# A change to a kernel

A Trainium2 kernel in Tile. Each change is traced through the code before it is run; then its result is given, and at the end why.

## The inputs

From the reference program:

~~~python
D_MODEL = 2048
BATCH = 1
SEQ = 256
DEPTH = 1
HEAD_DIM = 128
ATTN_HEADS = 8
ATTN_KV_HEADS = 2
ATTN_GROUP = ATTN_HEADS // ATTN_KV_HEADS
WINDOW = 128
ATTN_BLOCK = 128
N_BUCKETS = 32
MAX_DISTANCE = 128
DN_HEADS = 8
DN_KEY_DIM = 128
DN_VAL_DIM = 128
CONV_WIDTH = 5
DN_CHUNK = 64
MIX_WIDTH = ATTN_HEADS * HEAD_DIM + DN_HEADS * DN_VAL_DIM
PEER_HEADS = 8
PEER_NKEYS = 128
PEER_EXPERTS = PEER_NKEYS * PEER_NKEYS
PEER_QDIM = 256
PEER_HALF = PEER_QDIM // 2
PEER_TOPK = 16
PEER_BLOCK = 128
DEEPNORM_ALPHA = (2.0 * DEPTH) ** 0.25
DEEPNORM_BETA = (8.0 * DEPTH) ** -0.25
LN_EPS = 1e-5
RMS_EPS = 1e-6
SPLIT_SIZES = (ATTN_HEADS * HEAD_DIM, ATTN_KV_HEADS * HEAD_DIM, ATTN_KV_HEADS * HEAD_DIM,
               DN_HEADS * DN_KEY_DIM, DN_HEADS * DN_KEY_DIM, DN_HEADS * DN_VAL_DIM, DN_HEADS * DN_VAL_DIM,
               2 * DN_HEADS, 2 * DN_HEADS)
IN_WIDTH = int(sum(SPLIT_SIZES))
SPLIT_POINTS = tuple(int(c) for c in np.cumsum(SPLIT_SIZES)[:-1])
def setup_inputs(seed: int = 0) -> dict:
    key = jax.random.key(seed)
    ks = jax.random.split(key, 17)
    f32 = jnp.float32
    nrm = lambda k, shape, scale: jax.random.normal(k, shape, f32) * scale
    x = nrm(ks[0], (BATCH, SEQ, D_MODEL), 1.0)
    w_in = nrm(ks[1], (DEPTH, D_MODEL, IN_WIDTH), D_MODEL ** -0.5)
    conv_w = nrm(ks[2], (DEPTH, CONV_WIDTH, CONV_CH), CONV_WIDTH ** -0.5)
    a_log = jnp.log(jax.random.uniform(ks[3], (DEPTH, 2, DN_HEADS), f32, 1.0, 16.0))
    dt = jnp.exp(jax.random.uniform(ks[4], (DEPTH, 2, DN_HEADS), f32, math.log(1e-3), math.log(1e-1)))
    dt_bias = dt + jnp.log(-jnp.expm1(-dt))
    dn_norm_w = 1.0 + nrm(ks[5], (DEPTH, DN_VAL_DIM), 0.02)
    attn_sink = nrm(ks[6], (DEPTH, ATTN_HEADS), 0.5)
    rel_bias = nrm(ks[7], (N_BUCKETS, ATTN_HEADS), 0.5)
    w_out = nrm(ks[8], (DEPTH, MIX_WIDTH, D_MODEL), MIX_WIDTH ** -0.5 * DEEPNORM_BETA)
    ln1_g = 1.0 + nrm(ks[9], (DEPTH, D_MODEL), 0.02)
    ln1_b = nrm(ks[10], (DEPTH, D_MODEL), 0.02)
    peer_wq = nrm(ks[11], (DEPTH, D_MODEL, PEER_HEADS * PEER_QDIM), D_MODEL ** -0.5)
    peer_keys = nrm(ks[12], (DEPTH, 2, PEER_NKEYS, PEER_HALF), PEER_HALF ** -0.5)
    peer_u = nrm(ks[13], (DEPTH, PEER_EXPERTS, D_MODEL), D_MODEL ** -0.5)
    peer_v = nrm(ks[14], (DEPTH, PEER_EXPERTS, D_MODEL), DEEPNORM_BETA * PEER_HEADS ** -0.5)
    ln2_g = 1.0 + nrm(ks[15], (DEPTH, D_MODEL), 0.02)
    ln2_b = nrm(ks[16], (DEPTH, D_MODEL), 0.02)
    return {"x": x, "w_in": w_in, "conv_w": conv_w, "a_log": a_log, "dt_bias": dt_bias,
            "dn_norm_w": dn_norm_w, "attn_sink": attn_sink, "rel_bias": rel_bias, "w_out": w_out,
            "ln1_g": ln1_g, "ln1_b": ln1_b, "peer_wq": peer_wq, "peer_keys": peer_keys,
            "peer_u": peer_u, "peer_v": peer_v, "ln2_g": ln2_g, "ln2_b": ln2_b}
def setup_inputs(seed=0):
    import zlib
    import numpy as np
    out = dict(_drawn_inputs(seed))
    spreads = {}
    factors = {'dn_norm_w': 7.108, 'attn_sink': 41.436, 'ln2_g': 7.541, 'ln2_b': 7.966, 'rel_bias': 4.424}
    for name, (base, spread) in spreads.items():
        noise = np.random.default_rng([zlib.crc32(name.encode()), seed]).standard_normal(out[name].shape)
        drawn = base * np.exp(spread * noise) if base else spread * noise
        out[name] = __import__('jax').numpy.asarray(drawn.astype(out[name].dtype))
    for name, factor in factors.items():
        out[name] = (out[name] * factor).astype(out[name].dtype)
    return out
~~~

## The kernel

This version passes the check below. Parts that the changes do not touch are left out, as marked.

~~~python
from collections import deque
from contextlib import ExitStack
import numpy as np
import concourse.bass as bass
from concourse import mybir
F32 = mybir.dt.float32
F32R = mybir.dt.float32r
BF16 = mybir.dt.bfloat16
F16 = mybir.dt.float16
U32 = mybir.dt.uint32
I32 = mybir.dt.int32
AF = mybir.ActivationFunctionType
ALU = mybir.AluOpType
AX = mybir.AxisListType
PSUM = bass.MemoryType.PSUM
DRAM = bass.MemoryType.DRAM
P = 128
T = 256
TB = 2
D = 2048
KT = 16
AH = 8
KVH = 2
DH = 8
ALPHA = 2.0 ** 0.25
# ... lines 26 to 30 left out
NJ = 128
JH = 64
AHEAD = 200
ORDER = [0, 1, 4, 5, 2, 6, 7, 3]
LAST = {3: 0, 6: 4, 7: 7}
GROUP = 8
XP = [(0, 1), (1, 3), (4, 4), (8, 4), (12, 4)]
WAV = [(0, 1), (1, 3), (4, 3), (7, 3), (10, 3), (13, 3)]
WARM = 12
WARM1 = 10
UP = 2
DECAYS = {(1, 1): (2, 3), (2, 1): (3, 4), (3, 1): (4, 5), (3, 4): (5, 6), (4, 1): (6, 8)}
EXPS = {(2, 4): (2, 4), (4, 4): (4, 8)}
# ... lines 44 to 53 stand in the diff
    nc = tc.nc
    show = dbg or (lambda *_: None)
    ctx = ExitStack()
    with ctx:
        base = ctx.enter_context(tc.tile_pool(name="base", bufs=1))
        stm = ctx.enter_context(tc.tile_pool(name="stm", bufs=2))
        sml = ctx.enter_context(tc.tile_pool(name="sml", bufs=2))
        psum = ctx.enter_context(tc.tile_pool(name="psum", bufs=4, space=PSUM))
        dram = ctx.enter_context(tc.tile_pool(name="dram", bufs=1, space=DRAM))
        def gps():
            t = psum.tile([P, 512], F32, tag="g", name="gps", bufs=2)
            return t
        turn = [False, 0]
        def fps():
            turn[1] += turn[0]
            return (gps, sps)[turn[1] % 2]()
        def cps():
            t = psum.tile([P, 512], F32, tag="c", name="cps", bufs=4)
            return t
        def sps():
            t = psum.tile([P, 512], F32, tag="s", name="sps", bufs=2)
            return t
        def row(src):
            return bass.AP(tensor=src.tensor, offset=src.offset, ap=[[0, P], [1, D]])
        share = [128]
        depth = [stm, 4]
        def stream(src, w=512, into=None):
            n = src.shape[1]
            raw = stm.tile([P, 1024], F32, tag="raw", name="raw", bufs=3)
            nc.sync.dma_start(raw[:, :n], src)
            parts = []
            for c in range(0, n, w):
                if into:
                    hi, lo = (t[:, c // w] for t in into)
                else:
                    hi = depth[0].tile([P, 512], F32R, tag="hi", name="hi", bufs=depth[1])
                    lo = depth[0].tile([P, 512], F32R, tag="lo", name="lo", bufs=depth[1])
                m = w - share[0]
                with tc.high_priority(offset=AHEAD):
                    nc.scalar.activation(hi[:, :w], raw[:, c:c + w], AF.Copy)
                    nc.vector.tensor_sub(lo[:, :m], raw[:, c:c + m], hi[:, :m].bitcast(F32))
                    if m < w:
                        nc.gpsimd.tensor_sub(lo[:, m:w], raw[:, c + m:c + w], hi[:, m:w].bitcast(F32))
                parts.append((hi, lo))
            return parts
        def stationary(src):
            for half in range(2):
                parts = stream(src[half])
                for k in range(8):
                    hi, lo = parts[k // 4]
                    c = slice(k % 4 * P, k % 4 * P + P)
                    yield half * 8 + k, hi[:, c], lo[:, c]
        def block(src, m2):
            ps = fps()
            for kt, hi, lo in stationary(src):
                big = lambda s, e: nc.tensor.matmul(ps, hi, m2[:, kt].rearrange("p a t -> p (a t)"), start=s, stop=e)
                small = lambda: nc.tensor.matmul(ps[:, :T], lo, m2[:, kt, 0], start=False, stop=False)
# ... lines 111 to 117 left out
        def pieces(src, m2):
            ps = fps()
            for kt, hi, lo in stationary(src):
                for i, (w, s) in enumerate(((hi, 0), (hi, 1), (lo, 0))):
# ... lines 122 to 126 left out
        def narrow(src, m2):
            gen = pieces(src, m2)
            while True:
                try:
                    next(gen)
                except StopIteration as e:
                    return e.value
        def w_out_mms(acc, parts, p, first, last, tbs=(0, 1)):
            for c, (hi, lo) in enumerate(parts):
                for tb in tbs:
                    r = slice(tb * P, tb * P + P)
                    for j, (n, w) in enumerate(((0, hi), (0, lo), (1, hi))):
                        nc.tensor.matmul(acc[tb], mix2[:, p * 2 + c, n, r], w, start=first and c + j == 0,
                                         stop=last and c == 1 and j == 2)
        def w_out_quarter(q, acc):
            for p in ORDER:
                w_out_mms(acc, stream(a["w_out"][q, p]), p, p == ORDER[0], p == ORDER[-1])
                yield
        def gather(ps, out):
            tmp = uw.tile([P, T], F32, tag="tmp", name="tmp")
            nc.scalar.activation(tmp, ps[:, T:], AF.Copy)
# ... lines 148 to 169 left out
        V = nc.vector
        G = nc.gpsimd
        with tc.tile_pool(name="mixp", bufs=1) as mixp:
            mix2 = mixp.tile([P, KT, 2, T], F32R)
            with tc.tile_pool(name="fc", bufs=1) as fc, tc.tile_pool(name="fw", bufs=2) as fw:
# ... lines 175 to 177 left out
                def load_x(k, n):
                    raw = big("xr").rearrange("p (k u) t -> p k (u t)", u=2)[:, :n]
# ... lines 180 to 194 left out
                for m, (k0, n) in enumerate(WAV):
                    if m < len(XP):
                        split_x(*xs[m])
                    parts = stream(a["w_av"][:, k0 * 288:(k0 + n) * 288], 288)
# ... lines 199 to 217 left out
                cut = np.cumsum([0, 16, 16, 2 * P, 120, 3 * P, 1, AH])
                part = [cst[:, i:j] for i, j in zip(cut[:-1], cut[1:])]
# ... lines 220 to 224 left out
                ones = fw.tile([P, P], F32, tag="c2", name="ones", bufs=5)
# ... lines 226 to 293 left out
                split = lambda x: x.rearrange("p (b t) -> p b t", b=TB)
# ... lines 295 to 358 left out
                def substitute(h0):
                    hs = slice(h0, h0 + GROUP)
                    n = GROUP * 16
                    rows = lambda t: t[:n].rearrange("p m i -> p (m i)")
# ... lines 363 to 382 left out
                def chain(h):
                    kq, rv, brk = kqs[:, h], rvs[:, h], brks[:, h]
                    lt = lm[:, h]
                    flat = lambda t: t.rearrange("p m i -> p (m i)")
                    quad = lambda t: t.rearrange("p (m i) -> p m i", m=4)
                    def flip(x):
                        pt = cps()
# ... lines 390 to 392 left out
                    def off(x, li):
                        pp = cps()
# ... lines 395 to 519 left out
                def attend(h, qa):
# ... lines 521 to 552 left out
                    pt = fw.tile([P, 2, T], F32, tag="pt", name="pt", bufs=1)
# ... lines 554 to 618 left out
                def pairs():
                    for h in range(0, DH, 2):
                        for _ in zip(chain(h), chain(h + 1)):
# ... lines 622 to 627 left out
                def attention():
                    qa = yield from query_block(0)
                    for h in range(AH):
                        gen = attend(h, qa)
                        next(gen)
                        yield
                        if h + 1 < AH:
                            qa = yield from query_block(h + 1)
                        for _ in gen:
                            yield
                for k, _ in enumerate(attention()):
# ... lines 639 to 641 left out
                    if k == 6 * AH - 4:
                        accs = [[gps(), gps()]]
                        first = w_out_quarter(0, accs[0])
                    if 6 * AH - 4 <= k < 6 * AH - 1:
                        pump(first, 2)
                for _ in chains:
                    pass
                pump(first, 8)
            show("mix2", mix2.bitcast(F32))
            with tc.tile_pool(name="lnp", bufs=1) as lnp:
                hx = lnp.tile([P, TB, D], F32)
# ... lines 653 to 656 left out
                accs += [[cps(), cps()], [cps(), cps()], [sps(), sps()]]
                st = [lnp.tile([P, 4, 6], F32, name=f"st{tb}") for tb in range(TB)]
                h2 = mpool.tile([P, KT, 2, T], F32R, tag="m2", name="h2")
                def drain(tb, q):
                    c = slice(q * 512, q * 512 + 512)
                    V.scalar_tensor_tensor(hx[:, tb, c], hx[:, tb, c], ALPHA, accs[q][tb], op0=ALU.mult, op1=ALU.add)
# ... lines 663 to 668 left out
                def norm1(tb):
                    if tb:
                        pw = sps()
# ... lines 672 to 674 left out
                    rs, nb, _ = scales(st[tb])
                    for q in range(4):
                        y = hx[:, tb, q * 512:q * 512 + 512]
                        nc.scalar.activation(y, y, AF.Identity, scale=rs, bias=nb)
                        pth = cps()
# ... lines 680 to 683 left out
                        for k in range(4):
                            kt = q * 4 + k
                            V.tensor_scalar(ht[:, k], pv4[:, k], gb1[:, 0, kt:kt + 1], gb1[:, 1, kt:kt + 1],
                                            op0=ALU.mult, op1=ALU.add)
# ... lines 688 to 691 left out
                for _ in w_out_quarter(1, accs[1]):
                    pass
                drains(0)
                held = {}
                for n, _ in enumerate(w_out_quarter(2, accs[2])):
                    if n >= 8 - HOLD:
                        held[ORDER[len(held)]] = hold(ORDER[len(held)])
                drains(1)
                for tb in range(TB):
                    for n, p in enumerate(ORDER):
                        if p not in held:
                            held[p] = hold(p)
                        w_out_mms(accs[3], held[p], p, n == 0, n == 7, (tb,))
                    if tb == 0:
                        drains(2)
                    drain(tb, 3)
                    norm1(tb)
# ... lines 709 to 722 stand in the diff
        jt = up.tile([P, T], F16)
        gp = up.tile([P, 2, T], F16)
        twin = up.tile([P, P, 2], F16)
# ... lines 726 to 736 stand in the diff
        uw = rctx.enter_context(tc.tile_pool(name="uwr", bufs=2))
# ... lines 738 to 743 stand in the diff
            qt = rt.tile([P, T], F32, tag="qt", name="qt", bufs=3)
            nc.scalar.activation(qt, narrow(a["wq"][h * 2 + part], h2), AF.Copy)
            return h, part, qt
        def score(h, part, qt):
            if part == 0:
                scs[h] = [cps(), None]
            pss = scs[h][0]
            for tb in range(TB):
                nc.tensor.matmul(pss[:, (tb * 2 + part) * P:(tb * 2 + part + 1) * P], qt[:, tb * P:tb * P + P],
                                 keys[:, part], start=True, stop=True)
            if part == 1:
                sc = rt.tile([P, TB, 2, P], F32, tag="sc", name="sc", bufs=8)
                nc.scalar.activation(sc.rearrange("p a b c -> p (a b c)"), pss, AF.Copy)
                scs[h][1] = sc
        def top16(src, val, idx, w):
            V.max(val[:, 0:8], src)
            V.max_index(idx[:, 0:8], val[:, 0:8], src)
            V.match_replace(w, val[:, 0:8], src, -3.0e38)
            V.max(val[:, 8:16], w)
            V.max_index(idx[:, 8:16], val[:, 8:16], w)
        def route(h):
            sc = scs[h][1]
            for tb in range(TB):
                sv = rt.tile([P, 2, 16], F32, tag="sv", name="sv")
                si = rt.tile([P, 2, 16], U32, tag="si", name="si")
                w = rt.tile([P, 256], F32, tag="w", name="w")
                for part in range(2):
                    top16(sc[:, tb, part], sv[:, part], si[:, part], w[:, :P])
                yield
                cd = rt.tile([P, 16, 16], F32, tag="cd", name="cd")
                V.tensor_add(cd, sv[:, 0, :, None].to_broadcast([P, 16, 16]),
                             sv[:, 1, None, :].to_broadcast([P, 16, 16]))
                ti = rt.tile([P, 3, 16], U32, tag="ti", name="ti")
                top16(cd.rearrange("p a b -> p (a b)"), rout[tb][2][:, h], ti[:, 0], w)
                V.tensor_single_scalar(ti[:, 1], ti[:, 0], 4, op=ALU.logical_shift_right)
                V.tensor_single_scalar(ti[:, 2], ti[:, 0], 15, op=ALU.bitwise_and)
                ab = rt.tile([P, 2, 16], F16, tag="ab", name="ab")
                V.tensor_copy(ab, ti[:, 1:3])
                sf = rt.tile([P, 2, 16], F16, tag="sf", name="sf")
                V.tensor_copy(sf, si)
                yield
                oh = rt.tile([P, 2, 16, 16], F16, tag="oh", name="oh")
                for part in range(2):
                    V.tensor_tensor(oh[:, part], ab[:, part, :, None].to_broadcast([P, 16, 16]), iota16,
                                    op=ALU.is_equal)
                    V.tensor_tensor(oh[:, part], oh[:, part], sf[:, part, None, :].to_broadcast([P, 16, 16]),
                                    op=ALU.mult)
                    V.tensor_reduce(rout[tb][part][:, h], oh[:, part], axis=AX.X, op=ALU.add)
                yield
        def gates(tb):
            gv = rout[tb][2]
            b8 = lambda x: x.to_broadcast([P, 8, 16])
            top = rt.tile([P, 8, 1], F32, tag="top", name="top")
            V.tensor_copy(top, gv[:, :, 0:1])
            V.tensor_tensor(gv, gv, b8(top), op=ALU.subtract)
            nc.scalar.activation(gv, gv, AF.Exp)
            sm = rt.tile([P, 8], F32, tag="sm", name="sm")
            V.tensor_reduce(sm, gv, axis=AX.X, op=ALU.add)
            V.reciprocal(sm, sm)
            V.tensor_tensor(gv, gv, b8(sm[:, :, None]), op=ALU.mult)
# ... lines 804 to 806 left out
            pr = cps()
            for n in range(3):
                nc.tensor.transpose(pr[:, n * P:n * P + P], rout[tb][n].rearrange("p h s -> p (h s)"), ident)
            r = slice(tb * P, tb * P + P)
# ... lines 811 to 814 left out
            V.scalar_tensor_tensor(gp[:, 1, r], pg, GATE, gp[:, 0, r], op0=ALU.mult, op1=ALU.subtract)
        pair = lambda x, n: x.rearrange("p (g u) -> p g u", u=2)[:, :, None, :].to_broadcast([P, 4, n, 2])
        def one_hot(x):
            t = uw.tile([P, 4, P, 2], F16, tag="oa", name="oa", bufs=1)
            V.tensor_tensor(t, twin[:, None].to_broadcast([P, 4, P, 2]), pair(x, P), op=ALU.is_equal)
            return t
        def spread(stage):
            j0 = JH if stage else 0
            for t0 in range(0, T, 8):
                pgm = cps()
                ts = slice(t0, t0 + 8)
                oa = one_hot(it[:, ts])
                gb = uw.tile([P, 3, 4, JH, 2], F16, tag="gb", name="gb")
                ob = gb[:, 2]
                V.tensor_tensor(ob, twin[:, None, j0:j0 + JH].to_broadcast([P, 4, JH, 2]), pair(jt[:, ts], JH),
                                op=ALU.is_equal)
                for n in range(2):
                    V.tensor_tensor(gb[:, n], ob, pair(gp[:, n, ts], JH), op=ALU.mult)
                for t in range(8):
                    for n in range(2):
# ... lines 835 to 841 stand in the diff
                else:
                    V.scalar_tensor_tensor(dst, pvw, 1 / GATE, dst, op0=ALU.mult, op1=ALU.mult)
                yield
        def u_block(j):
            if routing[0]:
                act = narrow(a["u"][j], h2)
            else:
# ... lines 849 to 953 stand in the diff
                with tc.high_priority(offset=AHEAD):
                    nc.scalar.activation(hi, raw[:, c0:c0 + m], AF.Copy)
                    V.tensor_sub(lo, raw[:, c0:c0 + m], hi.bitcast(F32))
# ... lines 957 to 997 stand in the diff
            for h in range(8):
                for part in range(2):
                    q = q_block(h, part)
                    if last:
                        score(*last)
                    last = q
                    yield
            for j in range(NJ):
                u_block(j)
                if j == 0:
                    score(*last)
# ... lines 1009 to 1014 left out
        next(work), next(work), next(work)
        depth[:] = deep, DEEP
        for h in range(8):
            for n, _ in enumerate(route(h)):
                if n != 3:
                    next(work)
        for tb in range(TB):
            gates(tb)
            next(work)
        rctx.close()
        routing[0] = False
        depth[:] = stm, 4
# ... lines 1027 to 1033 stand in the diff
            while n and extra:
                if next(extra[0], True):
                    extra.pop(0)
                else:
# ... lines 1038 to 1091 stand in the diff
            for k in range(2):
                for n in range(2):
                    nc.sync.dma_start(tail[:, n], hnat_d[n * P:n * P + P]) if k == 0 else None
                    yield
                for n in range(2, 4):
                    nc.sync.dma_start(tail[:, n], row(a["ln2" if k else "ln1"][n - 2]))
                    yield
                if k == 0:
                    for n, op in ((2, ALU.mult), (3, ALU.add)):
                        for c in range(0, D, 1024):
                            nc.gpsimd.tensor_tensor(tail[:, 0:2, c:c + 1024], tail[:, 0:2, c:c + 1024],
                                                    tail[:, n:n + 1, c:c + 1024].to_broadcast([P, TB, 1024]), op=op)
                    for _ in range(16):
                        yield
        def finish_columns(tb, k, c0, c1, rs, nb, pool):
            y = tail[:, tb, c0:c1]
            g, b = tail[:, 2, c0:c1], tail[:, 3, c0:c1]
            if pool:
                nc.scalar.activation(y, y, AF.Identity, scale=rs, bias=nb[0])
                nc.gpsimd.tensor_tensor(y, y, g, op=ALU.mult)
                nc.gpsimd.tensor_tensor(y, y, b, op=ALU.add)
            else:
                V.scalar_tensor_tensor(y, y, nb[1], g, op0=ALU.subtract, op1=ALU.mult)
                V.scalar_tensor_tensor(y, y, rs, b, op0=ALU.mult, op1=ALU.add)
            (nc.scalar if k and pool else nc.sync).dma_start(a["out"][tb * P:tb * P + P, c0:c1], y)
        def combine(tb, scale):
            for n in range(4):
                y = tail[:, tb, n * 512:n * 512 + 512]
                if scale is not None:
                    V.scalar_tensor_tensor(y, y, scale, acc[tb][n], op0=ALU.mult, op1=ALU.add)
                yield V.bn_stats(st[tb][:, n], y)
        def finish_rows(tb, k, scale=ALPHA):
            for _ in combine(tb, scale):
                pass
            rs, nb, mu = scales(st[tb])
            for c0, c1, pool in CUTS[k]:
                finish_columns(tb, k, c0, c1, rs, (nb, mu), pool)
        over = up.tile([P, 1], I32, name="over")
# ... lines 1130 to 1136 stand in the diff
                for _ in load_tail():
                    pass
                for tb in range(TB):
                    y = tail[:, tb]
# ... lines 1141 to 1156 stand in the diff
                    for _ in combine(tb, None):
                        pass
# ... lines 1159 to 1174 stand in the diff
    i = np.arange(P)
    r, c = i[:, None], i[None, :]
    f = np.float32
    tri = np.stack([r <= c, r >= c], 1).astype(f)
    neg = np.where(tri > 0, f(0), f(NEG)).astype(f)
    lvl = np.stack([((r // (2 * b) == c // (2 * b)) & (r // b > c // b)).astype(f) for b in (32, 64)]
                   + [(r // 32 == c // 32).astype(f)], 1)
    return tri, neg, lvl
def _bucket():
    oh = np.zeros((33, 511), np.float32)
    for n in range(511):
# ... lines 1186 to 1189 left out
        else:
            k = d if d < 8 else min(15, 8 + sum(d >= t for t in (12, 16, 23, 32, 46, 64, 91)))
# ... lines 1192 to 1196 left out
def layout(inputs):
    import ml_dtypes
    i = {k: np.asarray(v) for k, v in inputs.items()}
    x = i["x"].reshape(T, D)
# ... lines 1201 to 1205 left out
    r = {
# ... lines 1207 to 1213 left out
        "ln1": np.stack([i["ln1_g"].reshape(D), i["ln1_b"].reshape(D)]),
# ... lines 1215 to 1217 left out
        "u": i["peer_u"][0].reshape(P, NJ, 2, KT // 2, P).transpose(1, 2, 4, 3, 0).reshape(NJ, 2, P, 1024),
        "v": i["peer_v"][0],
        "c_strict": np.triu(np.ones((P, P), np.float32), 1),
        "c_col": np.arange(1, P + 1, dtype=np.float32)[:, None],
        "ln2": np.stack([i["ln2_g"].reshape(D), i["ln2_b"].reshape(D)]),
# ... lines 1223 to 1229 left out
    return {k: np.ascontiguousarray(v) for k, v in r.items()}
def kernel(**inputs):
    import concourse.bacc as _bacc
    import concourse.tile as _tile
    from concourse.bass_utils import run_bass_kernel_spmd as _run
    arrays = layout(inputs)
    nc = _bacc.Bacc("TRN2", target_bir_lowering=False, num_devices=1)
    a = {k: nc.dram_tensor(k, v.shape, mybir.dt.from_np(v.dtype), kind="ExternalInput").ap()
         for k, v in arrays.items()}
    a["out"] = nc.dram_tensor("out", (T, D), F32, kind="ExternalOutput").ap()
# ... lines 1240 to 1242 left out
    return r.results[0]["out"].reshape(1, T, D)
~~~

## The check

Each version is built for the chip and then run in the instruction-level simulator with its race detector on. The run must end, and the outputs must be finite and agree with the reference within bounds. A version can fail by a data race, a semaphore race, a deadlock, NaN or inf, wrong values, a read of memory that it has not written, or a refusal by the build. The simulator fills memory that was never written with NaN and refuses most reads of bytes that still belong to an earlier tile. Tile gives a tile its slot at its first write; tiles of one tag take their slots in the order in which the code first writes them, while other ready work may be reordered; a deadlock over slots is found when the kernel is built. The race detector takes semaphore waits and drains, with what follows from them, as order. Queue order serves between TensorE's matmuls and transposes, except in the row-tile case below; on another engine it does not order a compute instruction's write after an earlier compute instruction's read, whatever the distance. It also counts as data races, when nothing orders them, two engines on one PSUM bank and 32-partition quadrant, reads included; two matmuls from different row tiles of one tiling mode into one bank and quadrant; and two Pool instructions in which different Q7 cores both read or both write the same 16 partitions, the cores being counted from each operand's start partition. A wait on an engine's compute instruction covers its earlier compute instructions. Most reads of SBUF or PSUM bytes last written under another tensor's name are refused, padding included.

## Change 1, to the kernel above

~~~diff
--- before.py
+++ after.py
@@ -44,10 +44,14 @@
 DEEP = 8
 LATE = 4
 HOLD = 4
-CAP = 40
 NL = JH * P
-READY = 27
-MIX = 29
+CB = 26
+CX = 14
+CT = CB + 2 * CX
+MIX = 45
+SWITCH = 6
+RAWS = 5
+LATE_X = 7
 CUTS = [[(0, 512, 0), (1024, 1536, 1), (512, 1024, 0), (1536, 2048, 1)],
         [(1664, 2048, 1), (0, 640, 0), (640, 1280, 0), (1280, 1664, 0)]]
 def build(tc, a, dbg=None):
@@ -709,14 +713,13 @@
         show("hnat", hnat_d)
         up = ctx.enter_context(tc.tile_pool(name="up", bufs=1))
         slots = []
-        cell = lambda h, j, tb: slots[1][:, tb, j] if h else slots[0][tb][:, j]
         strict = up.tile([P, P], F32)
         nc.gpsimd.dma_start(strict, a["c_strict"])
         one = up.tile([P, 2], F32)
         V.memset(one, 1.0)
-        totals = up.tile([P, 4], F32)
-        ids = [[[up.tile([P, CAP], U32, name=f"id{n}{h}{tb}") for n in "vw"] for tb in range(TB)] for h in range(2)]
-        rows_d = [[dram.tile([NL + 1, P], F32, name=f"rows{h}{tb}") for tb in range(TB)] for h in range(2)]
+        totals = up.tile([P, 2], F32)
+        ids = [[up.tile([P, CT], U32, name=f"id{n}{h}") for n in "vw"] for h in range(2)]
+        rows_d = [dram.tile([NL + 1, T], F32, name=f"rows{h}") for h in range(2)]
         iota = up.tile([P, P], F16)
         nc.gpsimd.dma_start(iota, a["c_iota"])
         it = up.tile([P, T], F16)
@@ -726,11 +729,6 @@
         V.tensor_copy(twin, iota[:, :, None].to_broadcast([P, P, 2]))
         col = up.tile([P, 1], F32)
         nc.gpsimd.dma_start(col, a["c_col"])
-        zero = up.tile([1, P], F32)
-        V.memset(zero, 0.0)
-        for h in range(2):
-            for tb in range(TB):
-                nc.gpsimd.dma_start(rows_d[h][tb][NL:NL + 1], zero)
         iota16 = iota[:, None, :16].to_broadcast([P, 16, 16])
         rctx = ExitStack()
         deep = rctx.enter_context(tc.tile_pool(name="deep", bufs=1))
@@ -738,6 +736,10 @@
         rt = rctx.enter_context(tc.tile_pool(name="rt", bufs=2))
         keys = rt.tile([P, 2, P], F32, tag="keys", name="keys", bufs=1)
         nc.gpsimd.dma_start(keys, a["keysT"])
+        zero = rt.tile([1, T], F32, tag="zero", name="zero", bufs=1)
+        V.memset(zero, 0.0)
+        for h in range(2):
+            nc.gpsimd.dma_start(rows_d[h][NL:NL + 1], zero)
         rout = [[rt.tile([P, 8, 16], F32, tag=f"r{n}{tb}", name="rout", bufs=1) for n in "ijg"] for tb in range(TB)]
         scs = {}
         def q_block(h, part):
@@ -835,7 +837,7 @@
                         nc.tensor.matmul(pgm[:, t * JH:t * JH + JH], oa[:, t // 2, :, t % 2],
                                          gb[:, n, t // 2, :, t % 2], start=n == 0, stop=n == 1)
                 c = slice(t0 % P, t0 % P + 8)
-                dst = slots[1][:, t0 // P, :, c] if stage else slots[0][t0 // P][:, :, c]
+                dst = slots[stage][:, :, t0 // P, c]
                 pvw = pgm.rearrange("p (t j) -> p j t", t=8)
                 if stage:
                     nc.scalar.activation(dst, pvw, AF.Copy, scale=1 / GATE)
@@ -849,105 +851,137 @@
                 act = uw.tile([P, T], F32, tag="act", name="act")
                 gather(block(a["u"][j], h2), act)
             if j < JH:
-                for tb in range(TB):
-                    nc.scalar.activation(cell(0, j, tb), act[:, tb * P:tb * P + P], AF.Gelu)
+                nc.scalar.activation(slots[0][:, j], act.rearrange("p (b t) -> p b t", b=TB), AF.Gelu)
             else:
                 nc.scalar.activation(act, act, AF.Gelu)
-                both = slots[1][:, :, j - JH]
+                both = slots[1][:, j - JH]
                 (V if light[0] else nc.gpsimd).tensor_tensor(both, both, act.rearrange("p (b t) -> p b t", b=TB),
                                                             op=ALU.mult)
         light = [False]
         routing = [True]
-        def send(h, tb, j0, j1):
-            src = slots[1][:, tb, j0:j1] if h else slots[0][tb][:, j0:j1]
-            nc.gpsimd.dma_start(rows_d[h][tb][:NL].rearrange("(i j) t -> i j t", j=JH)[:, j0:j1], src)
-        def positions(h, tb):
-            used = up.tile([P, JH], F32, tag="used", name="used")
-            for j0 in range(0, JH, 8):
-                src = slots[1][:, tb, j0:j0 + 8] if h else slots[0][tb][:, j0:j0 + 8]
-                V.tensor_reduce(used[:, j0:j0 + 8], src, axis=AX.X, op=ALU.max, apply_absolute_value=True)
-                yield
-            V.tensor_single_scalar(used, used, 0.0, op=ALU.not_equal)
+        def send(h, j0, j1):
+            nc.gpsimd.dma_start(rows_d[h][:NL].rearrange("(i j) t -> i j t", j=JH)[:, j0:j1],
+                                slots[h][:, j0:j1].rearrange("p j b t -> p j (b t)"))
+        def number(h):
+            use = up.tile([P, 4, JH], F32, tag="use", name="use")
+            both, only = use[:, 0], (use[:, 1], use[:, 2])
+            for tb in range(TB):
+                for j0 in range(0, JH, 8):
+                    V.tensor_reduce(only[tb][:, j0:j0 + 8], slots[h][:, j0:j0 + 8, tb], axis=AX.X,
+                                    op=ALU.max, apply_absolute_value=True)
+                    yield
+            pair2 = use[:, 1:3]
+            V.tensor_single_scalar(pair2, pair2, 0.0, op=ALU.not_equal)
+            V.tensor_mul(both, only[0], only[1])
+            V.tensor_tensor(pair2, pair2, use[:, None, 0].to_broadcast([P, TB, JH]), op=ALU.subtract)
+            yield
             pc = sps()
-            nc.tensor.matmul(pc[:JH, 0:2], used, one, start=True, stop=True)
-            cnt = up.tile([JH, 1], F32, tag="cnt", name="cnt")
-            V.tensor_copy(cnt, pc[:JH, 0:1])
+            for c in range(3):
+                nc.tensor.matmul(pc[:JH, 2 * c:2 * c + 2], use[:, c], one, start=True, stop=True)
+            cnt = up.tile([JH, 3], F32, tag="cnt", name="cnt")
+            V.tensor_copy(cnt, pc[:JH, 0:6:2])
+            yield
             pp = sps()
-            nc.tensor.matmul(pp[:, :JH], strict, used, start=True, stop=False)
-            nc.tensor.matmul(pp[:, :JH], cnt.to_broadcast([JH, P]), strict[:JH, :JH], start=False, stop=True)
-            V.tensor_scalar(used, used, 1.0, -4.0 * NL, op0=ALU.subtract, op1=ALU.mult)
-            rank = up.tile([P, 3, JH], U32, tag="rank", name="rank")
-            V.tensor_tensor(rank[:, 0], pp[:, :JH], used, op=ALU.add)
-            pt = sps()
-            nc.tensor.matmul(pt[:, 0:2], cnt.to_broadcast([JH, P]), one[:JH], start=True, stop=True)
-            n = h * 2 + tb
-            V.tensor_copy(totals[:, n:n + 1], pt[:, 0:1])
-            V.tensor_single_scalar(rank[:, 1], rank[:, 0], 127, op=ALU.bitwise_and)
-            V.tensor_single_scalar(rank[:, 2], rank[:, 0], 7, op=ALU.logical_shift_right)
+            for c in range(3):
+                r = pp[:, c * JH:c * JH + JH]
+                nc.tensor.matmul(r, strict, use[:, c], start=True, stop=False)
+                nc.tensor.matmul(r, cnt[:, c:c + 1].to_broadcast([JH, P]), strict[:JH, :JH], start=False, stop=True)
+            for c in range(3):
+                nc.tensor.matmul(pp[:, 256 + 2 * c:258 + 2 * c], cnt[:, c:c + 1].to_broadcast([JH, P]), one[:JH],
+                                 start=True, stop=True)
+            tot = up.tile([P, 3], F32, tag="tot", name="tot")
+            V.tensor_copy(tot, pp[:, 256:262:2])
+            exc = up.tile([P, 3], F32, tag="exc", name="exc")
+            V.tensor_scalar(exc[:, 1:3], tot[:, 1:3], float(CX * P), 0.0, op0=ALU.subtract, op1=ALU.max)
+            V.tensor_tensor(exc[:, 0:1], tot[:, 0:1], exc[:, 1:2], op=ALU.add)
+            V.tensor_tensor(totals[:, h:h + 1], exc[:, 0:1], exc[:, 2:3], op=ALU.add)
+            rank = up.tile([P, 2, JH], U32, tag="rank", name="rank")
+            place = up.tile([P, JH], F32, tag="place", name="place")
+            tmp = use[:, 3]
+            V.tensor_tensor(place, pp[:, 0:JH], both, op=ALU.mult)
+            for c, first in ((1, tot[:, 0:1]), (2, exc[:, 0:1])):
+                base = float((CB + (c - 1) * CX) * P)
+                move = up.tile([P, 1], F32, tag="move", name="move")
+                V.tensor_scalar_add(move, first, -base - CX * P)
+                V.tensor_scalar(tmp, pp[:, c * JH:c * JH + JH], CX * P - 0.5, move, op0=ALU.is_ge, op1=ALU.mult)
+                V.scalar_tensor_tensor(tmp, pp[:, c * JH:c * JH + JH], base, tmp, op0=ALU.add, op1=ALU.add)
+                V.tensor_tensor(tmp, tmp, use[:, c], op=ALU.mult)
+                V.tensor_tensor(place, place, tmp, op=ALU.add)
+            V.tensor_tensor(tmp, use[:, 0], use[:, 1], op=ALU.add)
+            V.tensor_tensor(tmp, tmp, use[:, 2], op=ALU.add)
+            V.tensor_scalar(tmp, tmp, 1.0, -4.0 * NL, op0=ALU.subtract, op1=ALU.mult)
+            V.tensor_tensor(rank[:, 0], place, tmp, op=ALU.add)
+            V.tensor_single_scalar(rank[:, 1], rank[:, 0], 7, op=ALU.logical_shift_right)
+            V.tensor_single_scalar(rank[:, 0], rank[:, 0], 127, op=ALU.bitwise_and)
             part = up.tile([P, 2, JH], F16, tag="part", name="part")
-            V.tensor_copy(part, rank[:, 1:3])
+            V.tensor_copy(part, rank)
             yield
-            got = up.tile([P, 2, CAP], F32, tag="got", name="got")
+            got = up.tile([P, 2, CT], F32, tag="got", name="got")
+            flat = got.rearrange("p n c -> p (n c)")
             for j0 in range(0, JH, 8):
                 js = slice(j0, j0 + 8)
                 oa = one_hot(part[:, 0, js])
-                rc = uw.tile([P, 3, 4, JH, 2], F16, tag="gb", name="rc")[:, :, :, :CAP]
-                V.tensor_tensor(rc[:, 0], twin[:, None, :CAP].to_broadcast([P, 4, CAP, 2]), pair(part[:, 1, js], CAP),
+                rc = uw.tile([P, 3, 4, JH, 2], F16, tag="gb", name="rc")[:, :, :, :CT]
+                V.tensor_tensor(rc[:, 0], twin[:, None, :CT].to_broadcast([P, 4, CT, 2]), pair(part[:, 1, js], CT),
                                 op=ALU.is_equal)
                 V.tensor_scalar_mul(rc[:, 1], rc[:, 0], col)
-                V.tensor_tensor(rc[:, 2], rc[:, 0], pair(iota[:, js], CAP), op=ALU.mult)
+                V.tensor_tensor(rc[:, 2], rc[:, 0], pair(iota[:, js], CT), op=ALU.mult)
+                yield
                 pi = sps()
                 for t in range(8):
-                    nc.tensor.matmul(pi[:, :2 * CAP], oa[:, t // 2, :, t % 2], rc[:, 1:3, t // 2, :, t % 2],
+                    nc.tensor.matmul(pi[:, :2 * CT], oa[:, t // 2, :, t % 2], rc[:, 1:3, t // 2, :, t % 2],
                                      start=t == 0, stop=t == 7)
-                flat = got.rearrange("p n c -> p (n c)")
                 if j0:
-                    V.tensor_add(flat, pi[:, :2 * CAP], flat)
+                    V.tensor_add(flat, pi[:, :2 * CT], flat)
                 else:
-                    V.tensor_copy(flat, pi[:, :2 * CAP])
-                yield
-            none = up.tile([P, CAP], F32, tag="none", name="none")
+                    V.tensor_copy(flat, pi[:, :2 * CT])
+            none = place[:, :CT]
             V.tensor_single_scalar(none, got[:, 0], 0.0, op=ALU.is_equal)
-            V.tensor_scalar(got[:, 1], got[:, 1], 1.0, float(h * JH - P), op0=ALU.mult, op1=ALU.add)
-            w = up.tile([P, CAP], F32, tag="wid", name="wid")
+            V.tensor_scalar_add(got[:, 1], got[:, 1], float(h * JH - P))
+            w = use[:, 0, :CT]
             V.scalar_tensor_tensor(w, got[:, 0], float(P), got[:, 1], op0=ALU.mult, op1=ALU.add)
-            V.tensor_scalar_max(ids[h][tb][0], w, 0.0)
+            V.tensor_scalar(ids[h][0], w, 0.0, float(P * NJ - 1), op0=ALU.max, op1=ALU.min)
             V.scalar_tensor_tensor(w, got[:, 0], float(JH), got[:, 1], op0=ALU.mult, op1=ALU.add)
             V.tensor_scalar_add(w, w, float(P - JH - h * JH))
-            V.scalar_tensor_tensor(ids[h][tb][1], none, float(NL + JH), w, op0=ALU.mult, op1=ALU.add)
+            V.scalar_tensor_tensor(w, none, float(NL + JH), w, op0=ALU.mult, op1=ALU.add)
+            V.tensor_scalar(w, w, 0.0, float(NL), op0=ALU.max, op1=ALU.min)
+            V.tensor_copy(ids[h][1][:, :CB], w[:, :CB])
+            for tb in range(TB):
+                r = slice(CB + tb * CX, CB + tb * CX + CX)
+                V.tensor_scalar(ids[h][1][:, r], w[:, r], 2.0, float(tb), op0=ALU.mult, op1=ALU.add)
             yield
-        sctx = [ctx.enter_context(ExitStack()) for _ in range(2)]
-        slots.append([None, None])
-        for tb in (1, 0):
-            slots[0][tb] = sctx[1 - tb].enter_context(tc.tile_pool(name=f"sp0{tb}", bufs=1, side="right")).tile(
-                [P, JH, P], F32, name=f"slots0{tb}")
+        sctx = ctx.enter_context(ExitStack())
+        slots.append(sctx.enter_context(tc.tile_pool(name="sp0", bufs=1, side="right")).tile(
+            [P, JH, TB, P], F32, name="slots0"))
         acc = [None, None]
         experts = a["v"]
-        def rows_of(w, h, tb, k):
-            t = w["pool"].tile([P, 2, P], F32, tag="w", name="w")
-            for c in range(2):
-                nc.gpsimd.indirect_dma_start(
-                    out=t[:, c], out_offset=None, in_=rows_d[h][tb],
-                    in_offset=bass.IndirectOffsetOnAxis(ap=ids[h][tb][1][:, k * 2 + c:k * 2 + c + 1], axis=0))
+        def fetch_rows(h, c, tbs):
+            n = len(tbs) * P
+            t = vs.tile([P, T], F32, tag="w", name="w", bufs=3)
+            nc.gpsimd.indirect_dma_start(
+                out=t[:, :n], out_offset=None, in_=rows_d[h].rearrange("r (k t) -> (r k) t", t=n),
+                in_offset=bass.IndirectOffsetOnAxis(ap=ids[h][1][:, c:c + 1], axis=0))
             return t
-        def row_parts(w, t, n):
-            wh = w["pool"].tile([P, 2, P], F32R, tag="wh", name="wh")
-            wl = w["pool"].tile([P, 2, P], F32R, tag="wl", name="wl")
+        def row_parts(t, n):
+            wh = vs.tile([P, T], F32R, tag="wh", name="wh", bufs=3)
+            wl = vs.tile([P, T], F32R, tag="wl", name="wl", bufs=3)
             nc.scalar.activation(wh[:, :n], t[:, :n], AF.Copy)
             V.tensor_sub(wl[:, :n], t[:, :n], wh[:, :n].bitcast(F32))
             return wh, wl
-        def fetch(w, h, tb, c):
-            raw = w["pool"].tile([P, D], F32, tag="vraw", name="vraw", bufs=w["raw"])
+        def raw_tile():
+            return vs.tile([P, D], F32, tag="vraw", name="vraw", bufs=RAWS)
+        def fetch(h, c):
+            raw = raw_tile()
             nc.gpsimd.indirect_dma_start(
                 out=raw, out_offset=None, in_=experts,
-                in_offset=bass.IndirectOffsetOnAxis(ap=ids[h][tb][0][:, c:c + 1], axis=0))
+                in_offset=bass.IndirectOffsetOnAxis(ap=ids[h][0][:, c:c + 1], axis=0))
             return raw
-        def halves(w, raw):
-            m = w["cols"]
+        def halves(raw):
+            m = 1024 if deep_v else 512
             for c0 in range(0, D, m):
-                if w["split"]:
-                    hi = w["pool"].tile([P, m], F32R, tag="vhi", name="vhi", bufs=w["split"])
-                    lo = w["pool"].tile([P, m], F32R, tag="vlo", name="vlo", bufs=w["split"])
+                if deep_v:
+                    hi = deep_v[0].tile([P, m], F32R, tag="vhi", name="vhi", bufs=4)
+                    lo = deep_v[0].tile([P, m], F32R, tag="vlo", name="vlo", bufs=4)
                 else:
                     hi = stm.tile([P, m], F32R, tag="hi", name="hi", bufs=4)
                     lo = stm.tile([P, m], F32R, tag="lo", name="lo", bufs=4)
@@ -957,41 +991,42 @@
                 for n in range(m // 512):
                     r = slice(n * 512, n * 512 + 512)
                     yield c0 // 512 + n, hi[:, r], lo[:, r]
-        def add(out, wh, wl, parts, first, last):
+        def add(tbs, wh, wl, parts, first, last):
             for n, hi, lo in parts:
-                for i, (x, y) in enumerate(((wh, hi), (wh, lo), (wl, hi))):
-                    nc.tensor.matmul(out[n], x, y, start=first and i == 0, stop=last and i == 2)
-        kit = [None]
-        def value_sum(h, tb, first, last):
-            n = CAP // 2
-            rows, parts, raws = {}, {}, {}
-            def load(k):
-                if k < n:
+                for k, tb in enumerate(tbs):
+                    c = slice(k * P, k * P + P)
+                    for i, (x, y) in enumerate(((wh, hi), (wh, lo), (wl, hi))):
+                        nc.tensor.matmul(acc[tb][n], x[:, c], y, start=tb in first and i == 0,
+                                         stop=tb in last and i == 2)
+        deep_v = []
+        def value_sum(items):
+            raws, rows, parts = {}, {}, {}
+            def get(c):
+                if c < len(items):
                     with tc.high_priority(offset=AHEAD):
-                        rows[k] = kit[0], rows_of(kit[0], h, tb, k)
-            def cut(k):
-                if k < n:
-                    w, t = rows.pop(k)
-                    parts[k] = row_parts(w, t, 2)
-            def top_up(c):
-                while c < CAP and sum(w is kit[0] for w, _ in raws.values()) < kit[0]["raw"] - 1:
+                        raws[c] = fetch(*items[c][:2])
+            def load(c):
+                if c < len(items):
                     with tc.high_priority(offset=AHEAD):
-                        raws[c] = kit[0], fetch(kit[0], h, tb, c)
-                    c += 1
-                return c
-            upto = top_up(0)
+                        rows[c] = fetch_rows(*items[c])
+            def cut(c):
+                if c < len(items):
+                    parts[c] = row_parts(rows.pop(c), len(items[c][2]) * P)
+            for c in range(RAWS - 1):
+                get(c)
             load(0)
             load(1)
+            cut(0)
             yield
-            cut(0)
-            for c in range(CAP):
-                w, raw = raws.pop(c)
-                upto = top_up(upto)
-                if c % 2 == 0:
-                    cut(c // 2 + 1)
-                    load(c // 2 + 2)
-                wh, wl = parts[c // 2]
-                add(acc[tb], wh[:, c % 2], wl[:, c % 2], halves(w, raw), first and c == 0, last and c == CAP - 1)
+            ever = [min(c for c, x in enumerate(items) if tb in x[2]) for tb in range(TB)]
+            over = [max(c for c, x in enumerate(items) if tb in x[2]) for tb in range(TB)]
+            for c, (h, k, tbs) in enumerate(items):
+                cut(c + 1)
+                load(c + 2)
+                wh, wl = parts.pop(c)
+                add(tbs, wh, wl, halves(raws.pop(c)), [tb for tb in tbs if ever[tb] == c],
+                    [tb for tb in tbs if over[tb] == c])
+                get(c + RAWS - 1)
                 yield
         def blocks():
             last = None
@@ -1027,7 +1062,7 @@
         uctx = ExitStack()
         uw = uctx.enter_context(tc.tile_pool(name="uw", bufs=2))
         sp1 = uctx.enter_context(tc.tile_pool(name="sp1", bufs=1))
-        slots.append(sp1.tile([P, TB, JH, P], F32, name="slots1"))
+        slots.append(sp1.tile([P, JH, TB, P], F32, name="slots1"))
         share[0] = 256
         extra = []
         def more(n):
@@ -1038,54 +1073,62 @@
                     n -= 1
         for n, _ in enumerate(spread(1)):
             next(work)
-            more(1)
-            if n == 15:
-                extra.append(positions(1, 0))
         while done[0] < JH:
             next(work)
-            more(1)
-        more(JH)
+        def mixed(h, tb, n):
+            both = [(h, c, (0, 1)) for c in range(CB)]
+            ones = [(h, CB + tb * CX + c, (tb,)) for c in range(CX)]
+            for k, x in enumerate(both):
+                yield x
+                yield from ones[k * n // CB:(k + 1) * n // CB]
+            yield from ones[n:]
+        items = [(0, CB + c, (0,)) for c in range(CX)] + list(mixed(0, 1, CX)) + list(mixed(1, 1, CX))
+        late = [(1, CB + c, (0,)) for c in range(CX)]
+        for k, x in enumerate(late[:-LATE_X]):
+            items.insert(len(items) - 3 * k - 2, x)
+        items += late[-LATE_X:]
         sp = spread(0)
-        steps = 0
-        vs = va = None
         for b in range(NJ - JH):
             next(work)
-            for _ in range((b + 1) * 4 // 3 - b * 4 // 3):
-                if next(sp, True) is None:
-                    steps += 1
-                    if steps % 16 == 0:
-                        tb = steps // 16 - 1
-                        for j0 in range(0, JH, 16):
-                            send(0, tb, j0, j0 + 16)
-                        extra.append(positions(0, tb))
-            more(2)
-            if b == 24:
-                extra.append(positions(1, 1))
-            if b % 8 == 1 and b > 8:
-                for tb in range(TB):
-                    send(1, tb, b - 9, b - 1)
-            if b == READY:
+            if b < 32:
+                next(sp)
+            if b == 16:
+                extra.append(number(0))
+            if b == 31:
+                for _ in sp:
+                    pass
+            if b == 32:
+                for j0 in range(0, JH, 16):
+                    send(0, j0, j0 + 16)
+            if 16 <= b < 24:
+                more(1)
+            elif 32 <= b < MIX:
+                more(2)
+            elif b >= MIX:
+                more(1)
+            if b == MIX - 3:
+                extra.append(number(1))
+                sctx.close()
+                vs = sctx.enter_context(tc.tile_pool(name="vs", bufs=2, side="right"))
+                acc[0] = [cps() for _ in range(4)]
+            if b == MIX - 1:
                 light[0] = True
                 share[0] = 128
-                sctx[1].close()
-                vs = sctx[1].enter_context(tc.tile_pool(name="vs", bufs=2, side="right"))
-                kit[0] = dict(pool=vs, raw=3, split=0, cols=512)
-                acc[0] = [cps() for _ in range(4)]
-                va = value_sum(0, 0, True, False)
+                va = value_sum(items)
                 next(va)
-            if b >= MIX:
+            if b % 8 == 1 and b > 8:
+                send(1, b - 9, b - 1)
+            if b >= MIX and (b + 1) * CX // (NJ - JH - MIX) > b * CX // (NJ - JH - MIX):
                 next(va)
-                if b % 8 == 0:
-                    next(va)
-        for tb in range(TB):
-            send(1, tb, JH - 8, JH)
+        send(1, JH - 8, JH)
+        acc[1] = [gps(), gps(), sps(), sps()]
+        for _ in range(SWITCH):
+            next(va)
+            more(2)
         more(JH)
-        for _ in va:
-            pass
-        acc[1] = [gps(), gps(), sps(), sps()]
         uctx.close()
         vw = ctx.enter_context(tc.tile_pool(name="vw", bufs=2))
-        kit[0] = dict(pool=vw, raw=4, split=3, cols=1024)
+        deep_v.append(vw)
         tail = mpool.tile([P, 4, D], F32, tag="m2", name="tail")
         st = [vw.tile([P, 4, 6], F32, name=f"st{tb}", bufs=1) for tb in range(TB)]
         def load_tail():
@@ -1130,7 +1173,7 @@
         def any_over():
             most = up.tile([P, 1], F32, name="most")
             V.reduce_max(most, totals, axis=AX.X)
-            V.tensor_single_scalar(over, most, CAP * P + 0.5, op=ALU.is_gt)
+            V.tensor_single_scalar(over, most, CB * P + 0.5, op=ALU.is_gt)
         def fallback():
             rv = nc.values_load(over[0:1, 0:1], min_val=0, max_val=1)
             with tc.If(rv > 0):
@@ -1141,16 +1184,15 @@
                     V.tensor_scalar_mul(y, y, ALPHA)
                     for h in range(2):
                         with tc.For_i(0, JH, 1) as j:
-                            w = kit[0]
-                            t = w["pool"].tile([P, 2, P], F32, tag="w", name="w")
-                            nc.sync.dma_start(t[:, 0:1], rows_d[h][tb][:NL].rearrange("(i j) t -> i j t", j=JH)[
-                                :, bass.ds(j, 1)])
-                            raw = w["pool"].tile([P, D], F32, tag="vraw", name="vraw", bufs=w["raw"])
+                            t = vs.tile([P, T], F32, tag="w", name="w", bufs=3)
+                            nc.sync.dma_start(t[:, None, :P], rows_d[h][:NL].rearrange("(i j) t -> i j t", j=JH)[
+                                :, bass.ds(j, 1), tb * P:tb * P + P])
+                            raw = raw_tile()
                             nc.sync.dma_start(raw.rearrange("p (o d) -> p o d", o=1),
                                               experts.rearrange("(i j) d -> i j d", j=NJ)[
                                                   :, h * JH:h * JH + JH][:, bass.ds(j, 1)])
-                            wh, wl = row_parts(w, t, 1)
-                            add(acc[tb], wh[:, 0], wl[:, 0], halves(w, raw), True, True)
+                            wh, wl = row_parts(t, P)
+                            add((tb,), wh, wl, halves(raw), (tb,), (tb,))
                             for n in range(4):
                                 z = tail[:, tb, n * 512:n * 512 + 512]
                                 V.tensor_add(z, z, acc[tb][n])
@@ -1159,16 +1201,13 @@
                 for k, tb in enumerate((1, 0)):
                     finish_rows(tb, k, None)
         tails = load_tail()
-        def tick(gen):
-            for _ in gen:
-                next(tails, None)
-        tick(value_sum(0, 1, True, False))
-        tick(value_sum(1, 1, False, True))
-        any_over()
-        vc = value_sum(1, 0, False, True)
-        next(vc)
-        finish_rows(1, 0)
-        tick(vc)
+        left = len(items) - CX - SWITCH
+        for n, _ in enumerate(va):
+            next(tails, None)
+            if n == 4:
+                any_over()
+            if n == left - 1 - LATE_X:
+                finish_rows(1, 0)
         finish_rows(0, 1)
         fallback()
 def _masks():
~~~

### Trace

1. The hunks, in order.
   - Constants: `CAP` and `READY` go. `CB = 26`, `CX = 14`, `CT = 54`, `MIX = 45`, `SWITCH = 6`, `RAWS = 5`, `LATE_X = 7` come in.
   - Tiles in `up` and `dram`: `ids[h]` becomes [P, 54], `rows_d[h]` becomes [8193, 256], `totals` has 2 columns, and `zero` moves into `rt`.
   - `spread`, `u_block` and `send` use the slots layout [P, JH, TB, P].
   - `positions` becomes `number(h)`: `use`, `cnt`, `tot`, `exc`, `rank`, `place`, `got`, and PSUM tag "s" through `sps()`.
   - Fetches: `fetch_rows`, `row_parts` and `fetch` use the `vs` pool. `value_sum` walks one list `items` for both token blocks.
   - Main loop: new timing of `number`, `send`, `sctx.close()`, `acc` and `va`. Fallback and final ticks are rewritten.

2. Layout. `dst = slots[stage][:, :, t0 // P, c]` is [P, 64, 8], and `pvw` is [P, 64, 8]. `slots[0][:, j]` is [P, 2, 128], matching `act.rearrange(...)`. `send` merges (b t) into 256 contiguous values, matching the width of `rows_d[h]`. These agree.

3. Ranks in `number`. Is each used row given one place?
   - `strict` as lhsT counts the earlier partitions. The `cnt` matmul adds the totals of earlier j.
   - For c = 1 with r ≥ 1792, the value is base + r + (tot0 − base − 1792) = tot0 + r − 1792, which continues after the shared rows. For c = 2 the start is `exc0` = tot0 + exc1. No two classes overlap while `totals` ≤ 3328.
   - An unused row gets (0 − 1)·(−32768) = 32768, whose shift by 7 is 256, outside 54.
   - Overflow can make sums that are no valid id. The new `min` clamps bound both gathers at 16383 and 8192, and `any_over` compares with 3328.5.

   Closed.

4. PSUM groups in `number`. `pc` takes three single-matmul groups in columns 0..5. `pp` takes three two-matmul groups in 0..191, then columns 256..261. The Trainium skill's PSUM page says `first_mm` clears bits over the bank, not data. Each group is complete before the next one starts, so no sum is lost.

5. Ids. For an empty place, got = 0, so w = −64 after the adds, and `none` adds 8256 to give 8192, the zero row. Columns from 26 up become 2·row + tb in the view `"r (k t) -> (r k) t"` with t = 128. The largest is 2·8192 + 1 = 16385, below 16386. `zero` [1, 256] covers both halves. The id is in bounds.

6. Order of spread(0), number(0) and the slots0 release. `spread(0)` yields 32 times, at b = 0..31. `number(0)` is appended at b = 16, after trip t0 = 128, so token block 0 is finished. `more(1)` at b = 16..23 makes the 8 reductions of tb = 0. The tb = 1 reductions begin at b = 32. `send(0, ...)` runs at b = 32. `sctx.close()` comes at b = 42, after all of these reads in program order.

7. Number of resumptions in `number`. The yields are 16 (reductions), 1 (after the subtract), 1 (after `cnt`), 1 (after `part`), 8 (one inside each j0 trip, before `pi = sps()`), and 1 at the end: 28. The j0 = 0 `pi` is made in resumption 21, j0 = 8 in 22, and j0 = 56 in 28, which also writes `ids`.
   - `number(0)`: 8 at b = 16..23 and 20 at b = 32..41, total 28. It is popped at b = 42.
   - `number(1)` is appended at b = 42, after that trip's `more(2)`. It gets 2 at b = 43, 2 at b = 44, and 1 for each of b = 45..63, which is 19. Total 23.

   So after the loop the `pi` tiles for j0 = 0, 8, 16 exist. Those for j0 = 24, 32, 40, 48, 56 are still to come, and `ids[1]` is not written.

8. Position of `va` at that point. The prologue runs at b = 44. The condition with (b + 1)·14 // 19 passes 47 − 33 = 14 times over b = 45..63. Items 0..13 are `(0, CB + c, (0,))` and write only `acc[0]`, the four "c" banks. Lookahead `get` reaches item 17 and `load` item 15, all h = 0, whose ids exist. `late` is inserted near the end of a list of 94, so item 14 remains `(0, 0, (0, 1))`.

9. After the loop comes `acc[1] = [gps(), gps(), sps(), sps()]`, then `next(va)` followed by `more(2)`. Does `number(1)` still find an "s" bank?
   - Tags are g with 2, c with 4 and s with 2, all 8 banks of PSUM.
   - The first `next(va)` processes item 14. `add` loops n = 0..3 and tb = 0, 1, so it writes `acc[1][2]` and `acc[1][3]`. These first writes take both "s" slots once the earlier `pi` and u-block tiles are released.
   - `more(2)` then makes resumption 24, whose `pi = sps()` for j0 = 24 is first written after them in code order and needs a slot of the same tag.

10. Can either slot become free in time? `acc[1][2]` and `acc[1][3]` are last accessed through `combine(1, ...)` in `finish_rows(1, 0)` (and again in the fallback). That follows the accumulation of tb = 1, which includes the `mixed(1, 1, CX)` items. Those items use `fetch(1, c)` with `ids[1][0]` and `fetch_rows` with `ids[1][1]`. Both come from `got`, which needs the five outstanding `pi` sums. So `pi` waits for the release of `acc[1]`, the release waits for the h = 1 items, and those wait for `pi`. Reordering other ready work does not help, since tiles of one tag are first written in code order. The removed code ran `more(JH)` before it made `acc[1]`. The new `more(JH)` stands after the six `next(va)`.

11. Could `number(1)` be popped sooner? `more` decrements n once per yield, and the shown branches give no further calls between b = 42 and the end. The gap is five banks' worth, so an off-by-one does not remove the cycle.

12. Remaining places. `send(1, 56, 64)` precedes any fetch of h = 1 rows in code order. Fallback shapes `t[:, None, :P]` and the DRAM slice are both [P, 1, 128]. `left` = 94 − 14 − 6 = 74, and the seven last items touch only tb = 0, so `finish_rows(1, 0)` is placed after the last tb = 1 item.

13. Weighing. The arithmetic, bounds and layouts hold in the printed lines. The slot cycle on PSUM tag "s" is fixed by code order and is met on every schedule, during slot allocation in the build. The forecast is a deadlock between `acc[1]` and the last `pi` tiles of `number(1)`.

Verdict before the run: it deadlocks (chance of passing: 4 in 100).

### Result

The version deadlocked.

~~~text
DeadlockException: Deadlock detected!
Tile oa_18924 (needed by I-18925, InstTensorTensor from kernel.py::821) is waiting for a slot of tag 'oa' (without tag= or offset=, a tile's tag is its name) of pool 'uw' (bufs=1); all of that tag's slots are held by oa_18811.
Tile rc_18942 (needed by I-18943, InstTensorTensor from kernel.py::925) is waiting for a slot of tag 'gb' of pool 'uw' (bufs=2); all of that tag's slots are held by rc_18813, rc_18926.
Tile sps_18914 (needed by I-18915, InstMatmult from kernel.py::932) is waiting for a slot of tag 's' of pool 'psum' (bufs=2); all of that tag's slots are held by sps_18860, sps_18861.
Tile wh_19334 (needed by I-19336, InstActivation from kernel.py::968) is waiting for a slot of tag 'wh' (without tag= or offset=, a tile's tag is its name) of pool 'vs' (bufs=3); all of that tag's slots are held by wh_19195, wh_19244, wh_19289.
Tile vraw_19329 (needed by I-19332, InstDMACopy from kernel.py::975) is waiting for a slot of tag 'vraw' (without tag= or offset=, a tile's tag is its name) of pool 'vs' (bufs=5); all of that tag's slots are held by vraw_19066, vraw_19139, vraw_19191, vraw_19231, vraw_19284.
Tile w_19416 (needed by I-19419, InstDMACopy from kernel.py::961) is waiting for a slot of tag 'w' (without tag= or offset=, a tile's tag is its name) of pool 'vs' (bufs=3); all of that tag's slots are held by w_19293, w_19338, w_19371.
If the tiles on a line above must be live at the same time, raise bufs= for their tag or give some of them another tag.
  line 1279, in kernel: with _tile.TileContext(nc) as tc:
~~~

## Trying a fix

Steps 9 and 10 found it. `sps_18914` is a `pi` tile of `number(1)`, and its two holders, `sps_18860` and `sps_18861`, are `acc[1][2]` and `acc[1][3]`. The `oa` and `rc` lines are later trips of `number(1)`; `wh`, `vraw` and `w` are stalled `value_sum` items.

~~~diff
--- before.py
+++ after.py
@@ -1122,9 +1122,8 @@
                 next(va)
         send(1, JH - 8, JH)
+        more(JH)
         acc[1] = [gps(), gps(), sps(), sps()]
         for _ in range(SWITCH):
             next(va)
-            more(2)
-        more(JH)
         uctx.close()
         vw = ctx.enter_context(tc.tile_pool(name="vw", bufs=2))
~~~

Five resumptions of `number(1)` remain, and `more(JH)` allows 64, so every `pi` and `ids[1]` is written before `acc[1]` takes the last banks. Item 14, the first to write `acc[1]`, comes afterwards. The finished list has 94 + 14 = 108 items, so `left` is 88 and `finish_rows(1, 0)` follows item 100, before seven items of token block 0. The patch adds no tile. The risk is a second fault that the deadlock hid, in pool space or a race. Chance of passing: 85 in 100.

The patched version passed the check.

The run confirms that finishing `number(1)` before `acc[1]` takes its banks cures the deadlock, and the check found no second fault; the patched version was not run on a chip. In code order the last five resumptions no longer alternate with the `SWITCH` items. Moving the append at `MIX - 3` earlier would not be enough alone: the `more` calls of the block loop allow 8 + 26 + 19 = 53 resumptions, and the two `number` generators need 56.

## Why change 1 failed

The deciding rule is in the check's description: tiles of one tag are first written in code order, and a deadlock over slots is found at build. When all of a tag's slots are held by tiles whose release waits for the next tile of that tag, none of them comes free. The kernel before the change was safe because all its `positions` generators had finished before it made `acc[1]`.

On a chip. The build stops while the instructions are being ordered, so no program exists and nothing reaches a chip.

The trace in hindsight. The forecast was right, with the right cause. Steps 7, 9 and 10 decided it, and the run of the patched version bears them out.

Step 12 is false where it says "`left` = 94 − 14 − 6 = 74". The list is 94 only before the 14 `late` items go in; it then has 108, so `left` is 88 and `finish_rows(1, 0)` runs at n = 80, after item 100. The seven remaining items still touch only token block 0, so the conclusion there stands.

The deadlock bears out step 11: `number(1)` was not finished sooner. The failing version never ran its rank arithmetic, ids and layouts; they ran first in the patched version, which passed.

To carry over. When a generator that draws PSUM tiles from a tag is moved later, count its remaining resumptions at the point where long-lived accumulators take that tag's slots, and check whether those accumulators' release depends on what the generator has still to do.
